# A change to a kernel

A Trainium2 kernel in raw Bass. Each change is traced through the code before it is run; then its result is given, and at the end why.

## The inputs

From the reference program:

~~~python
D_MODEL = 1024
BATCH = 1
SEQ = 256
DEPTH = 2
GRID_W = 64
CTX_LEN = 256
N_MIXERS = 3
N_MOD = 9
D_FF = 2816
MACARON_W = 0.5
NORM_EPS = 1e-6
NEG_INF = -1e9
DA_HEADS = 8
DA_HEAD_DIM = 64
DA_Q_BLOCK = 128
ROPE_BASE = 10000.0
ROPE_PAIRS = DA_HEAD_DIM // 4
NA_HEADS = 16
NA_HEAD_DIM = D_MODEL // NA_HEADS
NA_ROWS = 8
NA_COLS = 16
RW_HEAD = 64
RW_HEADS = D_MODEL // RW_HEAD
RW_DECAY_LORA = 64
RW_AAA_LORA = 64
RW_GATE_LORA = 160
RW_LN_EPS = 64e-5
HEAD_DIM = 64
N_EVEN = (DEPTH + 1) // 2
N_ODD = DEPTH // 2
D_FF_2 = ((8 * D_MODEL // 3 + 255) // 256) * 256
POOL_WINDOWS = (2, 4, 8, 16)
POOL_GROUPS = len(POOL_WINDOWS)
POOL_WIDTH = D_MODEL // 4
POOL_GC = POOL_WIDTH // POOL_GROUPS
ATTN_Q_HEADS = (3 * D_MODEL // 4) // HEAD_DIM
ATTN_KV_HEADS = ATTN_Q_HEADS // 3
GQA_GROUP = ATTN_Q_HEADS // ATTN_KV_HEADS
WINDOW = 128
ATTN_BLOCK = 128
ROPE_THETA = 10000.0
EVEN_IN = POOL_WIDTH + (ATTN_Q_HEADS + 2 * ATTN_KV_HEADS) * HEAD_DIM
CONV_CH = D_MODEL // 2
def setup_inputs(seed=0):
    out = dict(first_inputs(seed))
    for name, value in second_inputs(seed + 1).items():
        if name != "x":
            out[name + "_2"] = value
    return out
def setup_inputs(seed=0):
    import zlib
    import numpy as np
    out = dict(_drawn_inputs(seed))
    spreads = {}
    factors = {'na_rpb': 4.749,
     'ev_sink_2': 8.0,
     'cv_dw_b_2': 7.066,
     'cv_ln_g_2': 4.908,
     'cv_ln_b_2': 28.35,
     'ssm_conv_b_2': 3.985,
     'ssm_D_2': 6.189,
     'ssm_norm_w_2': 5.143}
    for name, (base, spread) in spreads.items():
        noise = np.random.default_rng([zlib.crc32(name.encode()), seed]).standard_normal(out[name].shape)
        drawn = base * np.exp(spread * noise) if base else spread * noise
        out[name] = jnp.asarray(drawn.astype(out[name].dtype))
    for name, factor in factors.items():
        out[name] = (out[name] * factor).astype(out[name].dtype)
    return out
~~~

## The kernel

This version passes the check below. Parts that the changes do not touch are left out, as marked.

~~~python
from contextlib import ExitStack
import numpy as np
import concourse.bass as bass
from concourse import mybir
F32 = mybir.dt.float32
F32R = mybir.dt.float32r
BF16 = mybir.dt.bfloat16
ACT = mybir.ActivationFunctionType
ALU = mybir.AluOpType
AX_X = mybir.AxisListType.X
P = 128
D = 1024
KT = D // P
SEQ = 256
BOTH = 2 * SEQ
# ... lines 16 to 41 left out
    at, out = 0, {}
# ... lines 43 to 88 left out
    tiles, units = [], []
# ... lines 90 to 108 left out
def build_program(nc, t, out):
    plan = weight_plan()
    slot_cols, first, count_of, source = [], {}, {}, []
    for name, src, row, n, cols in plan:
# ... lines 113 to 117 left out
    columns, n_columns = param_columns()
    ada = ada_plan(first)
    ada_done, ada_at = {}, {}
    for n, (g, layer, m, kt, conds) in enumerate(ada):
        ada_at.setdefault(g, []).append(n)
        ada_done[layer, m, conds] = n + 1
    first_after_da = next(n for n, a in enumerate(ada) if a[0] > first["in2x"])
    with ExitStack() as ctx:
# ... lines 126 to 134 left out
        def sem(name):
            return ctx.enter_context(nc.semaphore(name))
# ... lines 137 to 185 left out
        pairs = [ctx.enter_context(nc.psum_tensor(f"banks{2 * n}{2 * n + 1}", [P, 2, 512], F32)) for n in range(4)]
        bank = [pairs[n // 2][:, n % 2] for n in range(8)]
# ... lines 188 to 247 left out
        ring_pos = {g: q for q, g in enumerate(in_ring)}
# ... lines 249 to 265 left out
        def make_high(g):
# ... lines 267 to 271 left out
            elif ring_pos[g] >= RING:
# ... lines 273 to 311 left out
        def sum_first(tile, c, n):
# ... lines 313 to 319 left out
            elif n >= 2:
# ... lines 321 to 333 left out
        def sums_of_ctx(f):
            done = 2 * len(FIRST_PAIRS) + sum(len(tiles) for tiles in FIRST_CTX[:f])
            for i, tile in enumerate(FIRST_CTX[f]):
# ... lines 337 to 340 left out
        def load_ada(sp, n):
# ... lines 342 to 344 left out
            elif n:
# ... lines 346 to 348 left out
        def sum_ada(n):
# ... lines 350 to 355 left out
            for i, c in enumerate(conds):
# ... lines 357 to 380 left out
        def await_pre_mod(eng, s, c):
            layer, m = s // 3, 3 * (s % 3)
            eng.wait_ge(pre_mod_ready, 1 + max(n for n, (l, k, cs) in enumerate(pre_mods)
# ... lines 384 to 408 left out
        def y_pair(s, c, tt):
            return pairs[{(1, 0): [0, 1], (1, 1): [3, 2], (4, 0): [0, 1], (7, 0): [0, 1], (10, 0): [3, 2]}.get((s, c), [3, 1])[tt]]
        def u_pair(s, c, tt):
            if s >= 5:
                return pairs[[3, 2][tt]]
            return pairs[[3, 2][tt]] if (s, c) in ((0, 0), (1, 1), (4, 1)) else pairs[0]
# ... lines 415 to 628 left out
        def ffn_in_pe(s, c):
            pe = nc.tensor
            g0, b0 = first[f"in{s}{'xc'[c]}"], gates_before(s, c)
            def half_of(f, half, tt):
# ... lines 633 to 665 left out
                elif half == 1:
# ... lines 667 to 732 left out
        def out_pe(s, c, acts_hi, acts_lo, ready=None, after=None, between=None):
# ... lines 734 to 736 left out
            def slot(j, tt):
# ... lines 738 to 755 left out
                elif j == n - 1:
# ... lines 757 to 939 left out
        rope_done = sem("rope_done")
# ... lines 941 to 950 left out
        total = {"taken": 0, "rope": 0, "item": 0, "copy": 0, "sum": 0, "const": 0}
# ... lines 952 to 963 left out
        attn_pt1 = place("attn_probs_turned", [P, 2, 4, P], F32, offset=turned_at + 6 * BOTH * 4)
# ... lines 965 to 967 left out
        class Projection:
            def __init__(self, s, seg, kinds, aside=None):
                self.s, self.g0, self.kinds = s, first[seg], kinds
                self.base = total["taken"]
                self.release = None
                self.n = 2 * len(kinds)
                total["taken"] += self.n
                self.aside = aside or {}
                group, self.group, self.filled = -1, [], []
                for c, kind in enumerate(kinds):
# ... lines 978 to 993 left out
            def pe_chunk(self, c, tiles=(0, 1)):
# ... lines 995 to 998 left out
                for m in tiles:
# ... lines 1000 to 1009 left out
                    elif self.free_at(c, m) is not None and not self.filled[c]:
# ... lines 1011 to 1102 left out
        class Attention:
            LEAST, SUM, INVERSE, LEAST_CTX = 0, 1, 2, 2
            def __init__(self, items, keys, sinks=None, after=None, turn=0):
                self.turn = turn
                self.items, self.keys, self.sinks, self.after = items, keys, sinks, after
                self.n0, self.s0, self.c0 = total["item"], total["sum"], total["copy"]
                self.copies = keys // SEQ
                total["item"] += len(items)
                total["copy"] += self.copies * len(items)
                if sinks:
                    total["sum"] += 2 * len(items)
# ... lines 1114 to 1116 left out
            def scores(self, i):
                return pairs[(i + self.turn) % 2]
# ... lines 1119 to 1126 left out
            def score(self, i):
                pe = nc.tensor
                it = self.items[i]
                if "ready" in it:
                    pe.wait_ge(*it["ready"])
                if i >= 2:
                    pe.wait_ge(att_exp, 2 * (self.n0 + i - 1))
                for j in range(2):
                    ins = pe.matmul(self.scores(i)[:, j, 0:self.keys], it["q"][j], it["k"][j], start=True, stop=True)
                ins.then_inc(att_scored, 1)
            def pe(self):
                pe = nc.tensor
                n = len(self.items)
                for i in range(2, n + 3):
                    if i < n:
                        self.score(i)
# ... lines 1143 to 1154 left out
                    if i >= 3:
                        t_, it = i - 3, self.items[i - 3]
# ... lines 1157 to 1167 left out
            def exponentials(self, i):
# ... lines 1169 to 1176 left out
                if self.sinks:
                    for j in range(2):
                        head = self.items[i]["head"] + j
                        act.activation(sink_e[:, 2 * i + j:2 * i + j + 1], pcol("sink", head, head + 1), ACT.Exp,
                                       bias=self.col(self.LEAST, i, j)).then_inc(att_sum, 1)
            def act(self):
                act = nc.scalar
                n = len(self.items)
                nk = self.keys // P
                for i in range(2, n + 3):
# ... lines 1187 to 1201 left out
                    if i >= 3:
                        t_, it = i - 3, self.items[i - 3]
                        act.wait_ge(att_pv, self.n0 + t_ + 1)
                        act.activation(it["out"][0], self.out_bank(t_), ACT.Copy).then_inc(att_high, 1)
            def least(self, i):
                dve = nc.vector
                it = self.items[i]
# ... lines 1209 to 1219 left out
            def dve(self):
                dve = nc.vector
                n = len(self.items)
                for i in range(1, n + 4):
# ... lines 1224 to 1237 left out
                    if i >= 4:
                        t_, it = i - 4, self.items[i - 4]
# ... lines 1240 to 1253 left out
        def shift_act(r0, t_, ps, scale):
            act = nc.scalar
            if t_ >= 4:
                act.wait_ge(rope_done, r0 + t_ - 3)
# ... lines 1258 to 1261 left out
        def rope_dve(r0, t_, m, src, cos, sin, taken):
            dve = nc.vector
            dve.wait_ge(proj_taken, taken)
            if t_:
                dve.wait_ge(rope_done, r0 + t_)
            link(dve, dve.tensor_tensor(ta[:, 0, 0:SEQ], src[:, m, 0:SEQ], cos, ALU.mult))
            link(dve, dve.tensor_tensor(ta[:, 1, 0:SEQ], shifted[:, t_ % 4], sin, ALU.mult))
            dve.tensor_tensor(src[:, m, 0:SEQ], ta[:, 0, 0:SEQ], ta[:, 1, 0:SEQ], ALU.add).then_inc(rope_done, 1)
        class DiffAttention:
            def __init__(self, s=1):
# ... lines 1272 to 1282 left out
                self.r0 = total["rope"]
# ... lines 1284 to 1286 left out
                items = []
                for hh in range(KT):
                    for qt in range(4):
                        k0 = 0 if qt < 2 else SEQ
                        keys = BOTH - k0
                        items.append({
                            "maps": [(self.qk[j * HD:(j + 1) * HD, hh, qt * P:(qt + 1) * P],
# ... lines 1294 to 1296 left out
                self.items = items
                names = ["scored", "max", "exp", "probs", "turned", "copied", "pv", "taken", "mean", "root", "inverse",
# ... lines 1299 to 1302 left out
            def pe(self, pe):
# ... lines 1304 to 1306 left out
                self.score(0)
                self.proj.pe_chunk(14)
                pe.wait_ge(proj_taken, self.proj.base + 28)
                self.score(1)
# ... lines 1311 to 1322 left out
                out_pe(1, 0, tokens(self.ohi, 0), tokens(self.olo, 0),
                       ready=lambda k, tt: pe.wait_ge(self.sem["rest"], k + 1), after=turn_last)
                out_pe(1, 1, tokens(self.ohi, 1), tokens(self.olo, 1), after=after,
                       between=lambda: turn_pe(2, 0, 1))
            def act(self, act):
                g0 = self.proj.g0
                for c in range(16):
                    if c == 0:
                        ctx_act(1, c)
                    highs(g0 + c + LEAD)
                    if c == 0:
                        post_take_root(0, 1, 1)
                    if c == 1:
                        ctx_act(1, c)
                    if c >= 14:
                        self.exponentials(c - 14)
                    act.wait_ge(w_used, g0 + c + 1)
                    for m in range(2):
                        e, ps = 2 * c + m, self.proj.bank_of(c, m)
                        if 4 <= c < 12:
                            scale = 0.125 if e < 16 else 1.0
                            act.activation(self.qk[:, e - 8], ps, ACT.Copy, scale=scale)
                            ins = shift_act(self.r0, e - 8, ps, scale)
                            ins.then_inc(proj_taken, 1)
                        elif c % 2:
                            v = self.v[:, m if c < 4 else 2 + m, c % 4 // 2 * 512:(c % 4 // 2 + 1) * 512]
                            act.activation(v, ps, ACT.Copy).then_inc(proj_taken, 2)
                    if c == 2:
                        ctx_act(1, c)
                    if c == 3:
                        attention_setup_act(act)
                self.attend_act()
                self.root(1)
                for hh in range(4, KT):
                    self.high(hh)
            def dve(self, dve):
                g0 = self.proj.g0
                for c in range(16):
                    if c == 0:
                        ctx_dve(1, c)
                    rests(g0 + c + LEAD)
                    if c == 0:
                        post_add(0, 1, 1)
                    else:
                        ctx_dve(1, c)
                    if c == 3:
                        attention_setup_dve(dve)
                    sums_at(g0 + c)
                    if c == 5:
                        dve.wait_ge(const_landed, 16 * self.const)
                    if 5 <= c <= 12:
                        for m in (2 * c - 10, 2 * c - 9):
                            rope_dve(self.r0, m, m, self.qk, self.rope[:, 0:SEQ], self.rope[:, SEQ:],
                                     self.proj.base + 8 + m + 1)
                    if c >= 14:
                        self.largest(c - 14)
                dve.wait_ge(w_used, g0 + 16)
                self.attend_dve()
                self.mean(1)
                self.inverse(1)
                for hh in range(4, KT):
                    self.scale(hh)
                for hh in range(4, KT):
                    self.rest(hh)
            MINUS_MAX, SUM, REST = 0, 1, 2
            def maps_of(self, i):
                return slice(2 * (i % 2), 2 * (i % 2) + 2)
            def ratio(self, i):
                return attn_cols[:, self.REST, i:i + 1]
            def of_batch(self, n, what):
                at = 16 * n
                pairs_of = lambda row, j: attn_cols[:, row].rearrange("p (i j) -> p j i", j=2)[:, j, at:at + 16]
                return {"sum": pairs_of(self.SUM, 0), "mean": pairs_of(self.MINUS_MAX, 0),
                        "root": pairs_of(self.MINUS_MAX, 1),
                        "square": attn_cols[:, self.REST, 32 + at:48 + at],
                        "inverse": attn_cols[:, self.REST, at:at + 16]}[what]
            def o_bank(self, t_):
                return bank[4 + t_ % 2 * 3][:, 0:P]
            def turned_head(self, hh):
                return bank[5 if hh < 4 else 4 + (hh + 1) % 4]
# ... lines 1403 to 1416 stand in the diff
            def exponentials(self, i):
                act, S = nc.scalar, self.sem
                keys = self.items[i]["keys"]
                act.wait_ge(S["max"], i + 1)
                if i >= 2:
                    act.wait_ge(S["probs"], i - 1)
                for j in range(2):
                    m = 2 * i + j
                    act.activation(self.e[:, m % 4, 0:keys], self.scores(i)[:, j, 0:keys], ACT.Exp,
                                   bias=attn_cols[:, self.MINUS_MAX, m:m + 1],
                                   accum_out=attn_cols[:, self.SUM, m:m + 1]).then_inc(S["exp"], 1)
            def largest(self, i):
                dve, S = nc.vector, self.sem
                dve.wait_ge(S["scored"], i + 1)
                dve.tensor_reduce(attn_cols[:, self.MINUS_MAX, 2 * i:2 * i + 2],
                                  self.scores(i)[:, :, 0:self.items[i]["keys"]], AX_X, ALU.max, negate=True)\
                    .then_inc(S["max"], 1)
            def attend_pe(self):
# ... lines 1435 to 1441 stand in the diff
                    if 2 <= i < n + 2:
                        t_ = i - 2
                        pe.wait_ge(S["probs"], t_ + 1)
                        if t_:
                            pe.wait_ge(S["copied"], t_)
                        for kt in range(self.items[t_]["keys"] // P):
                            ins = pe.transpose(bank[6][:, kt * P:(kt + 1) * P],
                                               attn_p[:, t_ % 2, kt * P:(kt + 1) * P], ident[:])
                        ins.then_inc(S["turned"], 1)
                    if i >= 3:
                        t_ = i - 3
                        vs = self.items[t_]["v"]
                        pe.wait_ge(S["copied"], t_ + 1)
                        if t_ >= 2:
                            pe.wait_ge(S["taken"], t_ - 1)
                        for kt, v in enumerate(vs):
                            ins = pe.matmul(self.o_bank(t_), attn_pt1[:, t_ % 2, kt], v, start=kt == 0,
                                            stop=kt == len(vs) - 1)
                        ins.then_inc(S["pv"], 1)
                    for hh in self.at_step(i, 22):
                        self.turn_head(hh)
            def attend_act(self):
                act, S = nc.scalar, self.sem
                n = len(self.items)
                for i in range(2, n + 3):
                    if 2 <= i < n + 2:
                        t_ = i - 2
                        nk = self.items[t_]["keys"] // P
                        act.wait_ge(S["turned"], t_ + 1)
                        if t_ >= 2:
                            act.wait_ge(S["pv"], t_ - 1)
                        act.activation(attn_pt1[:, t_ % 2, 0:nk],
                                       bank[6][:, 0:nk * P].rearrange("p (k q) -> p k q", q=P),
                                       ACT.Copy).then_inc(S["copied"], 1)
                    if i < n:
                        self.exponentials(i)
                    if i == n:
                        load_table(ACT.Sqrt)
                    if i >= 3:
                        t_ = i - 3
                        act.wait_ge(S["pv"], t_ + 1)
                        act.activation(self.o[:, t_], self.o_bank(t_), ACT.Copy)
                        if t_ >= 8:
                            act.wait_ge(S["taken"], t_ - 7)
                        act.activation(junk[:, t_ % 8 * P:(t_ % 8 + 1) * P], self.o_bank(t_), ACT.Square, scale=P ** -0.5,
                                       accum_out=attn_cols[:, self.REST, 32 + t_:33 + t_]).then_inc(S["taken"], 1)
                    if i == 20:
                        self.root(0)
                    for hh in self.at_step(i, 23):
                        self.high(hh)
            def attend_dve(self):
                dve, S = nc.vector, self.sem
                n = len(self.items)
                for i in range(1, n + 2):
                    if 2 <= i < n:
                        self.largest(i)
                    if 1 <= i <= n:
                        t_ = i - 1
                        keys = self.items[t_]["keys"]
                        dve.wait_ge(S["exp"], 2 * t_ + 2)
                        link(dve, dve.reciprocal(self.ratio(t_), attn_cols[:, self.SUM, 2 * t_ + 1:2 * t_ + 2]))
                        link(dve, dve.scalar_tensor_tensor(self.ratio(t_), self.ratio(t_), minus_lam,
                                                           attn_cols[:, self.SUM, 2 * t_:2 * t_ + 1], ALU.mult,
                                                           ALU.mult))
                        if t_ >= 2:
                            dve.wait_ge(S["turned"], t_ - 1)
                        e = self.e[:, self.maps_of(t_), 0:keys]
                        dve.scalar_tensor_tensor(attn_p[:, t_ % 2, 0:keys], e[:, 1], self.ratio(t_), e[:, 0], ALU.mult,
                                                 ALU.add).then_inc(S["probs"], 1)
                    if i == 19:
                        self.mean(0)
                    if i == 21:
                        self.inverse(0)
                    for hh in self.at_step(i, 21):
                        self.scale(hh)
                    for hh in self.at_step(i, 24):
                        self.rest(hh)
            def mean(self, n):
                dve, S = nc.vector, self.sem
                dve.wait_ge(S["taken"], 16 * n + 16)
                link(dve, dve.tensor_tensor(self.of_batch(n, "mean"), self.of_batch(n, "sum"), self.of_batch(n, "sum"),
                                            ALU.mult))
                dve.scalar_tensor_tensor(self.of_batch(n, "mean"), self.of_batch(n, "mean"), EPS,
                                         self.of_batch(n, "square"), ALU.mult, ALU.add).then_inc(S["mean"], 1)
            def root(self, n):
                nc.scalar.wait_ge(self.sem["mean"], n + 1)
                nc.scalar.activation(self.of_batch(n, "root"), self.of_batch(n, "mean"), ACT.Sqrt)\
                    .then_inc(self.sem["root"], 1)
            def inverse(self, n):
                nc.vector.wait_ge(self.sem["root"], n + 1)
                nc.vector.reciprocal(self.of_batch(n, "inverse"), self.of_batch(n, "root"))\
                    .then_inc(self.sem["inverse"], 1)
            def scale(self, hh):
                dve, S = nc.vector, self.sem
                dve.wait_ge(S["inverse"], hh // 4 + 1)
                for t_ in range(4 * hh, 4 * hh + 4):
                    ins = dve.tensor_scalar(self.o[:, t_], self.o[:, t_], attn_cols[:, self.REST, t_:t_ + 1], None,
                                            ALU.mult)
                ins.then_inc(S["scaled"], 1)
            def turn_head(self, hh):
                pe, S = nc.tensor, self.sem
                pe.wait_ge(S["scaled"], hh + 1)
                if 1 <= hh <= 4:
                    pe.wait_ge(S["rest"], hh)
                for qt in range(4):
                    ins = pe.transpose(self.turned_head(hh)[:, qt * P:(qt + 1) * P], self.o[:, 4 * hh + qt], ident[:])
# ... lines 1548 to 1559 left out
        class Neighbourhood:
            def __init__(self, s=4):
# ... lines 1562 to 1574 left out
                items = []
                for pair in range(KT):
                    for qt in range(2):
                        cols = slice(qt * P, (qt + 1) * P)
                        both = (2 * pair, 2 * pair + 1)
                        items.append({
                            "q": [self.q[heads_in(hh), pair, cols] for hh in both],
                            "k": [self.k[heads_in(hh), pair, :] for hh in both],
                            "bias": [self.bias[:, 2 * hh + qt] for hh in both],
                            "v": [lambda kt, hh=hh: self.v[:, kt, hh * HD:(hh + 1) * HD] for hh in both],
                            "out": (self.ohi[:, pair, cols], self.olo[:, pair, cols])})
                self.att = Attention(items, BOTH, after={"pe": self.banks_taken_pe, "dve": lambda i: None})
# ... lines 1587 to 1597 left out
            def pe(self, pe):
# ... lines 1599 to 1601 left out
                self.att.score(0)
                self.proj.pe_chunk(14)
                pe.wait_ge(proj_taken, self.proj.base + 28)
                self.att.score(1)
# ... lines 1606 to 1611 left out
            def act(self, act):
                g0 = self.proj.g0
                for c in range(16):
# ... lines 1615 to 1624 left out
                    for m in range(2):
# ... lines 1626 to 1630 left out
                        elif c >= 12:
# ... lines 1632 to 1652 left out
        class Even:
            def __init__(self, s=7):
# ... lines 1655 to 1666 left out
                self.r0 = total["rope"]
# ... lines 1668 to 1670 left out
                self.mixed, self.taken, self.done = sem("pool_mixed"), sem("pool_taken"), sem("pool_done")
                items = []
                for n in range(0, EV_QH, 2):
                    kvs = [EV_HEADS[n + j] // 3 for j in range(2)]
                    assert [kv % 2 for kv in kvs] == [0, 1]
                    for qt in range(2):
                        cols = slice(qt * P, (qt + 1) * P)
                        items.append({
                            "q": [self.q[heads_in(j), 2 + n // 2, cols] for j in range(2)],
                            "k": [self.q[heads_in(j), kvs[j] // 2, :] for j in range(2)],
                            "bias": [self.const_tile[:, qt * SEQ:(qt + 1) * SEQ]] * 2, "head": n,
                            "v": [lambda kt, kv=kv: self.v[:, kt, kv * HD:(kv + 1) * HD] for kv in kvs],
                            "ready": (rope_done, self.r0 + 3 + n // 2),
                            "out": (self.ohi[:, 2 + n // 2, cols], self.olo[:, 2 + n // 2, cols])})
                self.att = Attention(items, SEQ, sinks=True, after={"pe": self.last_turns_pe, "dve": self.last_turns_dve},
# ... lines 1686 to 1689 left out
            def last_turns_dve(self, i):
                if 1 <= i < 3:
                    t_ = 5 + i
                    rope_dve(self.r0, t_, t_, self.q, self.rope[:, 0:SEQ], self.rope[:, SEQ:],
# ... lines 1694 to 1702 left out
            def pe(self, pe):
# ... lines 1704 to 1708 left out
                for c in range(1, 5):
# ... lines 1710 to 1722 left out
                    if c == 3:
                        pe.wait_ge(self.taken, 2)
# ... lines 1725 to 1730 left out
                self.att.score(0)
                self.proj.pe_chunk(5, (0,))
                pe.wait_ge(proj_taken, self.proj.base + 8)
                self.att.score(1)
# ... lines 1735 to 1741 left out
            def act(self, act):
                g0 = self.proj.g0
                load_table(ACT.Exp)
                for c in range(6):
# ... lines 1746 to 1750 left out
                    for m in range(2):
# ... lines 1752 to 1754 left out
                        elif c >= 2:
                            scale = 1.0 if e < 6 else -0.125
                            act.activation(self.q[:, e - 4], ps[:, 0:SEQ], ACT.Copy, scale=scale)
                            ins = shift_act(self.r0, e - 4, ps, scale)
                            ins.then_inc(proj_taken, 1)
                    if c == 2:
                        for n in range(2):
                            act.wait_ge(self.mixed, n + 1)
                            act.activation(self.pooled[:, n], bank[6 + n][:, 0:SEQ], ACT.Copy).then_inc(self.taken, 1)
                    if c == 3:
                        act.wait_ge(self.mixed, 3)
                        for n in range(2):
                            act.activation(self.ohi[:, n], bank[4 + n][:, 0:SEQ], ACT.Copy,
                                           scale=pcol("pool_scale", n, n + 1)).then_inc(self.taken, 1)
                self.att.act()
            def dve(self, dve):
                g0 = self.proj.g0
                for c in range(6):
# ... lines 1773 to 1780 left out
                    if c >= 3:
                        for t_ in (2 * c - 6, 2 * c - 5):
                            rope_dve(self.r0, t_, t_, self.q, self.rope[:, 0:SEQ], self.rope[:, SEQ:],
                                     self.proj.base + 4 + t_ + 1)
                    if c == 4:
                        for n in range(2):
                            dve.wait_ge(self.taken, 3 + n)
# ... lines 1788 to 1810 left out
        class Odd:
# ... lines 1812 to 1818 left out
            def __init__(self, s=10):
# ... lines 1820 to 1850 left out
                self.base = total["taken"]
# ... lines 1852 to 1954 left out
            def act(self, act):
# ... lines 1956 to 1960 left out
                for c in range(17):
# ... lines 1962 to 1991 left out
                    elif c == 4:
# ... lines 1993 to 2171 left out
            def exponents(self, hh):
                return pairs[3 - hh % 2].rearrange("p a n -> p (a n)")
# ... lines 2174 to 2203 left out
            def pe(self, pe):
# ... lines 2205 to 2236 left out
                for hh in range(SSM_H):
# ... lines 2238 to 2262 left out
                    for n, (way, st, (a, b), (l0, l1)) in enumerate(self.PARTS):
# ... lines 2264 to 2323 left out
        for n, (g, *_) in enumerate(ada):
# ... lines 2325 to 2330 left out
        store_spot = {s: g for g, s in store_after.items()}
# ... lines 2332 to 2338 left out
        for (s, c), g in gain_spots.items():
# ... lines 2340 to 2518 left out
    both = np.stack([a.reshape(2, 4, P, NF, CHUNK), b.reshape(2, 4, P, NF, CHUNK)], axis=4)
# ... lines 2520 to 2530 left out
    row, qc, kc = np.arange(4), np.arange(GRID_W), np.arange(GRID_W)
# ... lines 2532 to 2537 left out
    t_ = np.arange(SEQ)
# ... lines 2539 to 2559 left out
    sums = np.stack([le, le.T]).reshape(2, 2, P, SEQ).transpose(2, 0, 1, 3)
# ... lines 2561 to 2573 left out
def kernel(**inputs):
    import concourse.bacc as bacc
    from concourse.bass_utils import run_bass_kernel_spmd
    v = {k: np.asarray(a) for k, a in inputs.items()}
# ... lines 2578 to 2628 left out
    columns, n_columns = param_columns()
    params = np.zeros((P, n_columns), f)
    for name, (o, n) in columns.items():
# ... lines 2632 to 2634 left out
    arrays = {name: np.ascontiguousarray(a) for name, a in arrays.items()}
    nc = bacc.Bacc("TRN2", target_bir_lowering=False, num_devices=1, dynamic_dma_scratch_size=1024)
    t = {name: nc.dram_tensor(f"in_{name}", a.shape, mybir.dt.from_np(a.dtype), kind="ExternalInput").ap()
         for name, a in arrays.items()}
# ... lines 2639 to 2641 left out
    r = run_bass_kernel_spmd(nc, [{f"in_{name}": a for name, a in arrays.items()}], core_ids=[0])
    got = r.results[0]["out_x"]
    return got.reshape(1, SEQ, D)
~~~

## The check

Each version is built for the chip and then run in the instruction-level simulator with its race detector on. The run must end, and the outputs must be finite and agree with the reference within bounds. A version can fail by a data race, a semaphore race, a deadlock, NaN or inf, wrong values, a read of memory that it has not written, or a refusal by the build. The simulator fills memory that was never written with NaN and refuses most reads of bytes that still belong to an earlier tile. The race detector takes semaphore waits and drains, with what follows from them, as order. Queue order serves between TensorE's matmuls and transposes, except in the row-tile case below; on another engine it does not order a compute instruction's write after an earlier compute instruction's read, whatever the distance. It also counts as data races, when nothing orders them, two engines on one PSUM bank and 32-partition quadrant, reads included; two matmuls from different row tiles of one tiling mode into one bank and quadrant; and two Pool instructions in which different Q7 cores both read or both write the same 16 partitions, the cores being counted from each operand's start partition. A wait on an engine's compute instruction covers its earlier compute instructions. Most reads of SBUF or PSUM bytes last written under another tensor's name are refused, padding included.

## Change 1, to the kernel above

~~~diff
--- before.py
+++ after.py
@@ -1403,14 +1403,23 @@
             def at_step(self, i, first_step):
                 return [hh for hh in range(4) if i == first_step + 3 * hh]
             def scores(self, i):
-                return pairs[(i + 1) % 2]
+                hh, qt = divmod(i, 4)
+                if qt < 2:
+                    return pairs[(hh + qt + 1) % 2]
+                return pairs[(hh + 1) % 2][:, qt - 2].rearrange("p (j n) -> p j n", j=2)
             def score(self, i):
                 pe, S = nc.tensor, self.sem
                 it = self.items[i]
-                if i % 4 == 0:
-                    pe.wait_ge(rope_done, self.r0 + KT + i // 4 + 1)
-                if i >= 2:
-                    pe.wait_ge(S["exp"], 2 * i - 2)
+                hh, qt = divmod(i, 4)
+                if qt == 0:
+                    pe.wait_ge(rope_done, self.r0 + KT + hh + 1)
+                    if hh:
+                        pe.wait_ge(S["exp"], 2 * (i - 3) + 2)
+                elif qt == 1:
+                    if hh:
+                        pe.wait_ge(S["exp"], 2 * (i - 2) + 2)
+                else:
+                    pe.wait_ge(S["exp"], 2 * (i - qt) + 2)
                 for j, (q, k) in enumerate(it["maps"]):
                     ins = pe.matmul(self.scores(i)[:, j, 0:it["keys"]], q, k, start=True, stop=True)
                 ins.then_inc(S["scored"], 1)
@@ -1435,7 +1444,12 @@
                 pe, S = nc.tensor, self.sem
                 n = len(self.items)
                 for i in range(2, n + 3):
-                    if i < n:
+                    if i % 4 == 2 and i < n:
+                        self.score(i)
+                        self.score(i + 1)
+                    if i % 4 == 3 and i + 1 < n:
+                        self.score(i + 1)
+                    if i % 4 == 1 and i < n:
                         self.score(i)
                     if i == 3:
                         pe.wait_ge(proj_taken, self.proj.base + self.proj.n)
~~~

### Trace

**Step 1. The hunks.**
- 1a: `scores(i)` remaps the PSUM score area. Items with qt 0 and 1 take a whole pair. Items with qt 2 and 3 take one bank each of `pairs[(hh+1)%2]`, viewed as [P,2,256].
- 1b: `score` replaces the wait `exp >= 2i-2` by three waits chosen by qt. The `rope_done` wait is unchanged.
- 2: `attend_pe` moves the score calls to other loop steps. It touches `scored`, `exp`, `probs`, `turned`, `copied`, `pv`, `taken`.

**Step 2. Mapping.** `keys` is 512 for qt<2 and 256 for qt≥2.
- hh=0: item 0 in pair 1 (banks 2,3); item 1 in pair 0 (banks 0,1); item 2 in bank 2; item 3 in bank 3.
- hh=1: item 4 in pair 0; item 5 in pair 1; item 6 in bank 0; item 7 in bank 1.
- hh=7: item 28 in pair 0; item 29 in pair 1; item 30 in bank 0; item 31 in bank 1.

Items 0 and 1 keep their old pairs, so the calls in `pe`, `act` and `dve` at c=14,15 are unaffected.

**Step 3. Shapes.** `pairs[..][:, qt-2]` is [P,512] fp32. The rearrange gives [P,2,256], and `[:, j, 0:256]` is 1 KiB inside one bank. The reduce view `[:, :, 0:256]` is [P,2,256] into two columns. Both matmuls have `start=True, stop=True`. The second clears the bank's written-bits but not the data of the first, and nothing accumulates, so the values survive.

**Step 4. Two maps in one bank.** Before the change, j=0 and j=1 always wrote different banks of the pair. For qt≥2 they now write columns 0:256 and 256:512 of one bank. The operand line is `self.qk[j * HD:(j + 1) * HD, hh, qt * P:(qt + 1) * P]`. The definition of `HD` is left out; with 8 heads over `KT`=8 tiles, two maps per 128 partitions and `DA_HEAD_DIM = 64`, it is 64. So q for j=0 lies on partitions 0–63 and for j=1 on partitions 64–127. The k half of the tuple is left out, but the contraction must span the same 64 rows as q.

The Trainium skill, "TensorE: Matmul & The Clock Gate", states that the row of the tile position follows the operands' start partition, and that matmuls in distinct row groups run concurrently. Thus j=0 is row tile 0 and j=1 is row tile 64, both with K=64 and M=128, one tiling mode. Each writes all four quadrants.

Is anything between the two? The loop is `for j, (q, k) in enumerate(it["maps"]): ins = pe.matmul(...)`, with `ins.then_inc(S["scored"], 1)` after the loop. It holds no wait and no drain. The Trainium skill, "PSUM — Partial Sum Buffer", states that different row tiles may not access one bank at once, that software must synchronise them, and that disjoint columns do not help. The check excludes row tiles from queue order and counts this case as a data race. It first occurs at item 2: two matmuls into bank 2, loop step i=2. It is present on every schedule.

**Step 5. Which scores are issued when (n=32).**
- i=2: 2, 3. i=3: 4. i=4: none. i=5: 5. i=6: 6, 7. i=7: 8. i=9: 9.
- i=27: 28. i=29: 29. i=30: 30, 31. i=31: `32 < 32` is false. i=33 and i=34 fail `i < n`.

Every item 2..31 is scored once and in rising order, so `scored >= i+1` still means item i.

**Step 6. Overwrite waits.** `exp` reaches 2i+2 when item i's exponentials end.
- Items 2, 3 wait `2*(i-qt)+2` = 2, item 0 done. Item 0 is the previous user of banks 2,3.
- Item 4 (pair 0) waits `2*(4-3)+2` = 4, item 1 done, the previous user of pair 0.
- Item 5 (pair 1) waits `2*(5-2)+2` = 8, item 3 done. Item 2's exponentials come earlier on ScalarE, and a wait covers earlier instructions.
- Items 6, 7 wait 10, item 4 done, the user of pair 0.
- Item 8 (pair 1) waits 12, item 5. Item 9 (pair 0) waits 16, item 7.
- Items 30, 31 wait 58, item 28.

VectorE's read in `largest` precedes `act.wait_ge(S["max"], i + 1)`, so the `exp` waits cover it too. These waits are sufficient.

**Step 7. Engines on one bank.** For item 2 in bank 2, TensorE writes, `largest(2)` waits `scored >= 3`, and `exponentials(2)` waits `max >= 3`. Item 3 is in bank 3 meanwhile, so `largest(3)` beside `exponentials(2)` meets no common bank. Item 4's write to banks 0,1 overlaps only reads of banks 2,3. Cross-engine collisions are excluded by those waits.

**Step 8. Deadlock.**
- TensorE i=2: score 2, 3 need `exp >= 2`, issued in `act` at c=14. Then transpose 0 needs `probs >= 1`, given by VectorE i=1.
- TensorE i=3: score 4 needs `exp >= 4` (c=15) and `rope_done >= r0+10`; rope work is issued for c≤12 and depends on nothing in the attend loops.
- TensorE i=5: score 5 needs `exponentials(3)`, ScalarE i=3, which needs `turned >= 2` (TensorE i=3), `max >= 4`, `probs >= 2`. All come earlier.
- TensorE i=6: needs `exponentials(4)`, ScalarE i=4, needing `turned >= 3` (TensorE i=4) and `max >= 5` (VectorE i=4, score 4 issued at i=3).
- TensorE i=7: score 8 needs `exponentials(5)`, ScalarE i=5, needing `turned >= 4` (TensorE i=5, after score 5) and `max >= 6`. VectorE i=5 follows i=4, which needs `exp >= 8` and `turned >= 2`.

Each score is issued at or before its old step and waits on an item no later than the old i-2. No cycle forms, and the pattern repeats every four steps.

**Step 9. After the loop.** Banks 0–3 are reused by `out_pe`. Their waits are left out; `ready` waits on `rest`, which follows all attention stages. Semaphore totals are unchanged: 32 `scored`, 64 `exp`.

**Step 10. Weighing.** The waits close the overwrite hazards and no deadlock arises. One fault remains: for qt≥2 the two maps, from row tiles 0 and 64, write one bank and the same quadrants with no wait between them. It is certain and is met at item 2 in bank 2. The forecast is a data race, a PSUM bank conflict between row tiles.

Verdict before the run: it fails with a data race (chance of passing: 4 in 100).

### Result

The version failed with a data race.

~~~text
PsumBankConflict: PSUM bank conflict (core 0): PE WRITE(banks23) and the earlier PE WRITE(banks23) both use PSUM bank 2, partitions 0-31, and nothing orders them: the earlier instruction is PE instruction #2317 and engine PE is only synchronized with PE instructions through #2266. PSUM collision: two Tensor Engine matmuls from different row tiles (stationary operands at SBUF partitions 0 and 64, tiling mode 64x128) write the same PSUM bank quadrant (partitions 0-127 and 0-127) without ordering. The PE array runs different row tiles of one tiling mode concurrently; on trn2 this is NRT error 1004 (PSUM_COLLISION) at 4 or more fp32 columns per matmul and silently wrong sums at 1-2 columns.
Prior Instruction I-13812 :  PE Matmult wait:S[da_exp]>=2 out=[dt.float32@banks23_set:[[1024, 128], [1, 256]]] in=[dt.float32@da_qk_97_set+4352:[[8192, 64], [1, 256]], dt.float32@da_qk_97_set+256:[[8192, 64], [1, 128]]] start_tensor_calc=True stop_tensor_calc=True tile_size=(64, 128) tile_position=(0, 0) 
Current Instruction I-13813 :  PE Matmult out=[dt.float32@banks23_set+256:[[1024, 128], [1, 256]]] in=[dt.float32@da_qk_97_set+528640:[[8192, 64], [1, 256]], dt.float32@da_qk_97_set+524544:[[8192, 64], [1, 128]]] start_tensor_calc=True stop_tensor_calc=True tile_size=(64, 128) tile_position=(64, 0)  update:S[da_scored]++1
~~~

## Trying a fix

Step 4 found it: the prior and current instructions are item 2's j=0 and j=1 matmuls, tile positions (0, 0) and (64, 0), both in `banks23` bank 2. The maps need separate banks; VectorE and ScalarE must then treat each half-width item pair as sharing both banks.

~~~diff
--- before.py
+++ after.py
@@ -1407,5 +1407,5 @@
                 if qt < 2:
                     return pairs[(hh + qt + 1) % 2]
-                return pairs[(hh + 1) % 2][:, qt - 2].rearrange("p (j n) -> p j n", j=2)
+                return pairs[(hh + 1) % 2][:, :, (qt - 2) * SEQ:(qt - 1) * SEQ]
             def score(self, i):
                 pe, S = nc.tensor, self.sem
@@ -1427,5 +1427,5 @@
                 act, S = nc.scalar, self.sem
                 keys = self.items[i]["keys"]
-                act.wait_ge(S["max"], i + 1)
+                act.wait_ge(S["max"], i + 2 if i % 4 == 2 else i + 1)
                 if i >= 2:
                     act.wait_ge(S["probs"], i - 1)
@@ -1437,5 +1437,5 @@
             def largest(self, i):
                 dve, S = nc.vector, self.sem
-                dve.wait_ge(S["scored"], i + 1)
+                dve.wait_ge(S["scored"], i + 2 if i % 4 == 2 else i + 1)
                 dve.tensor_reduce(attn_cols[:, self.MINUS_MAX, 2 * i:2 * i + 2],
                                   self.scores(i)[:, :, 0:self.items[i]["keys"]], AX_X, ALU.max, negate=True)\
~~~

Each map keeps its own bank, and items 2 and 3 meet there only in the same row tile. `largest(2)` waits for score 3, and `exponentials(2)` waits for `largest(3)`, so no two engines share a bank. The new risk is a deadlock: ScalarE step 2 now needs VectorE step 3's first operation, but VectorE's earlier steps need only earlier exponentials and turns, up to item 30. The `exp` waits still cover each pair's last user. A pass is likely. Chance of passing: 91 in 100.

The patched version passed the check.

The run met no race and no deadlock; the patched version was not run on a chip. The patch cures the fault and keeps the early scores. It gives up the placing of each half-width item in a bank of its own, and with it the overlap of `largest(3)` with `exponentials(2)`. No run tested its two waits alone. The forecast's "need only earlier exponentials and turns" is false: VectorE also waits for `scored`, `taken`, `root` and, likely in the left-out lines of `rest`, for `high`. The scores come from the same or an earlier step and the others from earlier steps, so no cycle forms.

## Why change 1 failed

The deciding rule stands in the message and in the Trainium skill, "PSUM — Partial Sum Buffer": different row tiles of one tiling mode must not write one bank and quadrant at once, and software has to order them. Before the change, `return pairs[(i + 1) % 2]` protected the same loop, because the index j then selected the bank.

A chip would be harmed: the skill page reports error 1004 at 4 or more fp32 columns per matmul, and these write 256 (not run on a chip).

The trace in hindsight. Step 4 decided it, and the run bore it out. Its inference from left-out lines, `HD` = 64 and k on the same rows as q, is confirmed by the tile sizes and positions in the message.

Step 9 is wrong in one claim, with no bearing on the verdict: `rest` does not follow all attention stages, since `attend_dve` calls `self.rest(hh)` for heads 0 to 3 at steps 24, 27, 30 and 33, ahead of the wait in `mean(1)` for the last items' `taken`. The score banks are free for `out_pe` because `attend_pe` waits for `probs` to reach 32, which follows `exp` reaching 64.

The first run failed at item 2. The patched version keeps the `exp` waits of step 6 and the schedule of step 5, and its pass bears out both, together with the reuse in step 9. Step 8's argument held with the two longer waits added. Step 7 rests on items 2 and 3 lying in different banks; the patched version has them share both, so its separation comes from the new waits instead.

To carry over. When a change packs two matmul outputs into one PSUM bank, check the start partitions of their operands: matmuls from different row tiles of one tiling mode that write the same bank and quadrant need a wait or a drain between them, even at disjoint columns. Separate banks or separate quadrants also avoid the conflict.
